# A change to a kernel

A Trainium2 kernel in raw Bass. Each change is traced through the code before it is run; then its result is given, and at the end why.

## The inputs

From the reference program:

~~~python
D_MODEL = 1024
BATCH = 1
SEQ = 256
DEPTH = 2
DEC_BATCH = 8
DEC_SEQ = 8
PAST_LEN = 1024
PAGE_SIZE = 128
N_MIXERS = 2
N_GDN_LAYERS = (DEPTH + 1) // 2
N_NSA_LAYERS = DEPTH // 2
RMS_EPS = 1e-6
GDN_QK_HEADS = 8
GDN_V_HEADS = 16
GDN_DK = 128
GDN_DV = 128
GDN_QK_DIM = GDN_QK_HEADS * GDN_DK
GDN_V_DIM = GDN_V_HEADS * GDN_DV
GDN_CONV_CH = 2 * GDN_QK_DIM + GDN_V_DIM
GDN_CONV_W = 4
GDN_CHUNK = 64
GDN_PROJ = GDN_CONV_CH + GDN_V_DIM + 2 * GDN_V_HEADS
NSA_HEADS = 16
NSA_KV_GROUPS = 4
NSA_GROUP_SIZE = NSA_HEADS // NSA_KV_GROUPS
NSA_DH = 64
NSA_Q_DIM = NSA_HEADS * NSA_DH
NSA_KV_DIM = NSA_KV_GROUPS * NSA_DH
NSA_N_KV = 6
NSA_N_GATES = 3
NSA_PROJ = NSA_Q_DIM + NSA_N_KV * NSA_KV_DIM + NSA_N_GATES * NSA_HEADS
CMP_STRIDE = 16
CMP_LEN = 2 * CMP_STRIDE
CMP_HIDDEN = 256
SEL_BLOCK = 64
SEL_TOPN = 8
WINDOW = 512
NSA_Q_BLOCK = 64
NEG_INF = -1e30
FORCE_SCORE = 1e9
D_FF = 2816
FFN_CONV_W = 3
kernel_name = "hybrid_gdn_nsa_convffn_step"
~~~

The reference program's inputs, by name, type and shape:

~~~text
x_prompt: float32 [1, 256, 1024]
x_sample: float32 [8, 8, 1024]
cache_nsa_kv: float32 [1, 80, 128, 4, 4, 64]
cache_nsa_win: float32 [1, 8, 512, 2, 4, 64]
state_gdn_s: float32 [1, 8, 16, 128, 128]
state_gdn_conv: float32 [1, 8, 3, 4096]
state_ffn_conv: float32 [2, 8, 2, 2816]
page_table: int32 [8, 8]
gdn_norm: float32 [1, 1024]
gdn_w_in: float32 [1, 1024, 6176]
gdn_conv_w: float32 [1, 4, 4096]
gdn_a_log: float32 [1, 16]
gdn_dt_bias: float32 [1, 16]
gdn_out_norm: float32 [1, 128]
gdn_w_out: float32 [1, 2048, 1024]
nsa_norm: float32 [1, 1024]
nsa_w_in: float32 [1, 1024, 2608]
nsa_cmp_pe: float32 [1, 2, 32, 64]
nsa_cmp_w1: float32 [1, 2, 32, 64, 256]
nsa_cmp_w2: float32 [1, 2, 256, 64]
nsa_w_out: float32 [1, 1024, 1024]
ffn_norm: float32 [2, 1024]
ffn_w_up: float32 [2, 1024, 5632]
ffn_conv_w: float32 [2, 3, 2816]
ffn_w_down: float32 [2, 2816, 1024]
final_norm: float32 [1024]
~~~

## The kernel

This version passes the check below. Parts that the changes do not touch are left out, as marked.

~~~python
from contextlib import ExitStack
import numpy as np
import concourse.bass as bass
from concourse import mybir
ALU = mybir.AluOpType
ACT = mybir.ActivationFunctionType
F32 = mybir.dt.float32
F32R = mybir.dt.float32r
I32 = mybir.dt.int32
AX = mybir.AxisListType
P = 128
D = 1024
KD = D // P
TP, NB, TQ = 256, 8, 8
# ... lines 15 to 35 left out
STRIDE, CLEN, CHID = 16, 32, 256
NSUB = PAST // STRIDE
NCMP = NSUB - 1
PSUB = TP // STRIDE
PCMP = PSUB - 1
SELB, TOPN = 64, 8
# ... lines 42 to 61 left out
def constants():
    parts, where, at = [], {}, 0
# ... lines 64 to 116 left out
    for s in range(NB):
        ok = (k[None, :] // TQ == s) & (k[None, :] % TQ <= t[:, None] % TQ)
# ... lines 119 to 135 left out
        self.sem, self.order, self.at, self.first = sem, order, 0, len(order) if lag else 1 if loop else 0
        self.index = {name: n for n, name in enumerate(order)}
        assert len(self.index) == len(order)
    def step(self, name):
        assert self.order[self.at] == name, (name, self.order[self.at])
        self.at = (self.at + 1) % len(self.order)
        return 1
    def count(self, name, it=0):
        return it * len(self.order) + self.index[name] + 1 + self.first
    def all_before(self, it, extra=0):
        return it * len(self.order) + extra + self.first
class Space:
    def __init__(self, low, high, cut, size):
        self.low, self.high, self.cut, self.size, self.at = low, high, cut, size, 0
    def take(self, *dims, parts=P, off=None):
        n = int(np.prod(dims))
        if off is None:
            off = self.at
            self.at += n
        assert off + n <= self.size and (off >= self.cut or off + n <= self.cut), (off, n)
        ap = self.high[0:parts, off - self.cut:off - self.cut + n] if off >= self.cut else self.low[0:parts, off:off + n]
        return shaped(ap, dims)
# ... lines 158 to 164 left out
def build(nc, ins, outs, where, base_cols):
    ctx = ExitStack()
    with ctx:
        def sem(name):
            return ctx.enter_context(nc.semaphore(name))
        def steps(name, order, loop=False, lag=False):
            return Steps(sem(name), order, loop, lag)
# ... lines 172 to 176 left out
        psum = ctx.enter_context(nc.psum_tensor("psum", [P, 8, 512], F32))
        space = Space(sbuf_low, sbuf_high, cut, size)
# ... lines 179 to 188 left out
        ident, ones = const("ident"), const("ones")
# ... lines 190 to 205 left out
        xpg_at = space.at = cut
# ... lines 207 to 241 left out
        space.at = phase
# ... lines 243 to 255 left out
        for half in range(2):
# ... lines 257 to 274 left out
        def pe_start(pe):
# ... lines 276 to 290 left out
            pe.wait_ge(act_steps.sem, act_steps.count("g5"))
            turn(8)
            pe.wait_ge(rows_in, 16 * 7)
            pe.wait_ge(dve_steps.sem, dve_steps.count("g6"))
# ... lines 295 to 297 left out
            pe.wait_ge(act_steps.sem, act_steps.count("g7"))
# ... lines 299 to 310 left out
        def act_start(act):
# ... lines 312 to 320 left out
            for k in range(KD):
                act.wait_ge(dve_steps.sem, dve_steps.count(f"scaled{k}"))
                act.copy(hT_rounded[:, k, :], g_low(k)).then_inc(x_hi, 1)
# ... lines 324 to 328 left out
        def dve_start(dve):
# ... lines 330 to 336 left out
            def add_squares(c):
                sq = hT[:, :, CHUNKS[c]]
                dve.wait_ge(act_steps.sem, act_steps.count(f"square{c}"))
                dve.tensor_tensor(sq[:, 0:4], sq[:, 0:4], sq[:, 4:8], ALU.add).then_inc(dve_steps.sem, dve_steps.step(f"half{c}"))
                dve.wait_ge(dve_steps.sem, dve_steps.count(f"half{c}"))
# ... lines 342 to 355 left out
            dve.wait_ge(dve_steps.sem, dve_steps.count("g6"))
# ... lines 357 to 437 left out
        def stream(sp, name, source, only=None):
# ... lines 439 to 460 left out
        def high_part(act, name, i, j, kn, free=False):
# ... lines 462 to 466 left out
            act.copy(dst[:, 0:kn * P], slot(w)[:, 0:kn * P]).then_inc(hi_done, 1)
# ... lines 468 to 548 left out
        space.at = phase
        qkv = space.take(NCT, T)
        z = space.take(VH, T)
        core = space.at
# ... lines 553 to 585 left out
        def act_gdn_in(act):
# ... lines 587 to 590 left out
            def copy_rows(g):
                act.wait_ge(tails_turned, g + 1)
                act.copy(conv_rows[:, 1024 * g:1024 * g + 1024].rearrange("p (a b) -> p a b", a=2), psum[0:27, 4:6, :]).then_inc(rows_copied, 1)
            act.wait_ge(small_in, 16 * 4)
            act.copy(w_ab_hi, w_ab).then_inc(ab_split, 1)
# ... lines 596 to 613 left out
            for j in range(NCT, 48):
# ... lines 615 to 618 left out
                act.activation(z[:, j - NCT, :], bank("gdn_in", u, l)[:, 0:T], ACT.Silu).then_inc(lane_free[l], 1)
# ... lines 620 to 624 left out
        def pool_gdn_in(pool):
            pool.wait_ge(S1["act"].sem, S1["act"].count("g8"))
# ... lines 627 to 645 left out
        space.at = core
        rows4 = space.take(4, T, parts=VH)
        gtok = space.take(3, 4, VH)
# ... lines 649 to 681 left out
        def dve_gates(dve):
            dve_steps, act_steps = S4["dve"], S4["act"]
            dve.memset(gtok, 0.0).then_inc(dve_steps.sem, dve_steps.step("pad"))
# ... lines 685 to 690 left out
            dve.tensor_scalar(gx[0], gx[0], 1.0, None, ALU.add).then_inc(dve_steps.sem, dve_steps.step("den"))
            dve.wait_ge(dve_steps.sem, dve_steps.count("den"))
# ... lines 693 to 723 left out
            dve.tensor_copy(gtok[:, 0:2], turned[:, 0:2]).then_inc(dve_steps.sem, dve_steps.step("tok"))
            dve.tensor_copy(gtok[TS:P, 2, C_N, :], turned[TS:P, 2, C_N, :])
            dve.tensor_copy(gtok[0:TS, 2], turned[0:TS, 2]).then_inc(dve_steps.sem, dve_steps.step("toks"))
        def pe_gates(pe):
# ... lines 728 to 734 left out
            def spread(j):
                if j >= 4:
                    pe.wait_ge(dve_steps.sem, dve_steps.count(f"out{j - 4}"))
                pe.matmul(psum[:, j % 4, 0:T], ident[0:VH, j:j + 1].to_broadcast([VH, P]), inv_qk, start=True, stop=True).then_inc(
# ... lines 739 to 748 left out
            pe.matmul(psum[TS:P, 5, at:at + VH], gx[1][:, TP:T], ident[0:VH, 0:VH], start=True, stop=True).then_inc(S4["pe"].sem, S4["pe"].step("turned"))
            pe_bias_products(pe)
        space.at = scratch
# ... lines 752 to 778 left out
        both = lambda names: [f"{x}{h}" for x in names for h in range(2)]
# ... lines 780 to 792 left out
        at = idle_at
# ... lines 794 to 797 left out
        TURNED = 3
# ... lines 799 to 880 left out
        def hidden_part(pe, u, v, m, t, half):
            if t == 0 and half == 0:
                pe.wait_ge(C["act"].sem, C["act"].count(f"c{m}", u))
            blocks = turned[m % TURNED].rearrange("p (x n) -> p x n", x=8)[:, :, half:half + NCMP]
# ... lines 885 to 917 left out
        def hidden_silu(act, u, v, t):
            act.wait_ge(C["pe"].sem, C["pe"].count("h0" if t == 0 else "u7", u))
            act.wait_ge(C["pe"].sem, C["pe"].count("o", u - 1))
            act.activation(cmp_hid[t], psum[:, H_BANK[t], 0:4 * NC2], ACT.Silu, bias=pe_bias[:, 2 * v + t:2 * v + t + 1]).then_inc(C["act"].sem, C["act"].step(f"h{t}"))
# ... lines 922 to 943 left out
        def pe_core_pair(pe, i, v):
# ... lines 945 to 975 left out
            for k in range(1, SMALL):
                blocks_of = [(h, c) for h in range(2) for c in range(3 if k < 3 else 2)]
                for name, bank, a, b, ready in (("cp", B_BANK[0], at_c, X_c, "x0" if k == 1 else f"cy{k - 1}"), ("cx", B_BANK[1], Y_c, P_c, f"cp{k}")):
                    pe.wait_ge(dve_steps.sem, dve_steps.count(ready, i))
                    pe.matmul(psum[0:32, bank, 4 * P - 8:4 * P], compact[1 if name == "cp" else 3][:, 0:32], ident[:, 0:8], start=True, stop=True)
                    for h, c in blocks_of:
                        for q in range(4):
                            r = slice(32 * q, 32 * q + 32)
# ... lines 984 to 1017 left out
            for h in range(2):
                pe.wait_ge(act_steps.sem, act_steps.count(f"v{h}", i))
                pe.wait_ge(dve_steps.sem, dve_steps.count(f"p{LEVELS - 1}{h}", i))
                for u in range(3):
                    last = pe.transpose(psum[:, A_BANK[h], u * P:(u + 1) * P], hd[h]["v"][:, u * P:(u + 1) * P], ident)
# ... lines 1023 to 1035 left out
            for h in range(2):
# ... lines 1037 to 1039 left out
                pe.matmul(psum[:, A_BANK[h], 0:P], d["Y"][:, 0:P], d["R"][:, 0, :], start=True, stop=True)
                last = pe.matmul(psum[0:TS, A_BANK[h], P:2 * P], d["Y"][0:TS, TP:T], d["R"][0:TS, 2, :], start=True, stop=True)
# ... lines 1042 to 1052 left out
                pe.matmul(psum[:, B_BANK[h], P:2 * P], kS[:, P:2 * P], d["S"][:, 0, :], start=True, stop=True).then_inc(pe_steps.sem, pe_steps.step(f"ks1{h}"))
            fill(24, 26)
            for h in range(2):
                d = hd[h]
                pe.wait_ge(dve_steps.sem, dve_steps.count(f"r1{h}", i))
                pe.matmul(psum[:, B_BANK[h], 2 * P:3 * P], d["Y"][:, P:2 * P], d["R"][:, 1, :], start=True, stop=True).then_inc(pe_steps.sem, pe_steps.step(f"v1{h}"))
# ... lines 1059 to 1071 left out
            for h in range(2):
# ... lines 1073 to 1076 left out
                for x, b in ((0, A_BANK[h]), (1, B_BANK[h])):
                    r = slice(32 * x, 32 * x + 32)
# ... lines 1079 to 1081 left out
        def act_core(act):
# ... lines 1083 to 1088 left out
            act.copy(bias_rows, psum[:, 6, 0:CHID]).then_inc(bias_act, 1)
            act.wait_ge(bias_pe, 2)
            act.copy(pe_bias, psum[:, 4, 0:4]).then_inc(bias_act, 1)
# ... lines 1092 to 1097 left out
        def take(act, i, x):
            if x == "k":
                return act.copy(kS[:, 0:T], one(qkv[:, bass.ds(QKH + i, 1), :]))
            return act.copy(qS, one(qkv[:, bass.ds(i, 1), :]))
        def act_core_pair(act, g, i, v):
# ... lines 1103 to 1105 left out
            for h in range(2):
                act.copy(hd[h]["v"][:, 0:T], one(qkv[:, bass.ds(2 * QKH + 2 * i + h, 1), :])).then_inc(act_steps.sem, act_steps.step(f"v{h}"))
            act.wait_ge(pe_steps.sem, pe_steps.count("ktok", i))
            act.copy(ktok, psum[:, B_BANK[1], 0:W3].rearrange("p (u c) -> p u c", u=3)).then_inc(act_steps.sem, act_steps.step("ktok"))
# ... lines 1110 to 1119 left out
            for h in range(2):
                for u in range(3):
                    last = act.activation(hd[h]["kdec"][:, u, :], ktok[:, u, :], ACT.Copy, scale=gtok[:, u, C_E, bass.ds(2 * i + h, 1)])
# ... lines 1123 to 1125 left out
            for h in range(2):
                act.wait_ge(pe_steps.sem, pe_steps.count(f"vtok{h}", i))
                for u in range(3):
                    r = P if u < 2 else TS
                    last = act.activation(hd[h]["R"][0:r, u, :], psum[0:r, A_BANK[h], u * P:(u + 1) * P], ACT.Copy,
                                          scale=gtok[0:r, u, C_B, bass.ds(2 * i + h, 1)])
                last.then_inc(act_steps.sem, act_steps.step(f"r{h}"))
            for h in range(2):
                act.wait_ge(pe_steps.sem, pe_steps.count(f"ks{h}", i))
                act.activation(hd[h]["vn"][TS:P, 2, :], psum[TS:P, B_BANK[h], 3 * P:4 * P], ACT.Copy,
                               scale=gtok[TS:P, 2, C_N, bass.ds(2 * i + h, 1)]).then_inc(act_steps.sem, act_steps.step(f"qs{h}"))
            copy_turned_rows(act, i, 6)
            copy_turned_rows(act, i, 7)
            for h in range(2):
                act.wait_ge(pe_steps.sem, pe_steps.count(f"o{h}", i))
                act.copy(one(o_heads[:, bass.ds(2 * i + h, 1), :]), psum[:, A_BANK[h], 0:T]).then_inc(act_steps.sem, act_steps.step(f"o{h}"))
# ... lines 1142 to 1147 left out
        def rows_of(dve, i, h):
            return dve.tensor_scalar(row_src[h], rows4[:, 0:2, :], ident[0:VH, bass.ds(2 * i + h, 1)], None, ALU.mult)
        def dve_core(dve):
# ... lines 1151 to 1159 left out
            for h in hd:
                dve.tensor_copy(h["qkd"][TS:P, TP:T], ident[TS:P, TS:P]).then_inc(pads, 1)
            col = lambda parts, u, c, i, h: gtok[0:parts, u, c, bass.ds(2 * i + h, 1)]
            with dve.Fori(0, QKH) as i:
# ... lines 1164 to 1179 left out
                    dve.tensor_tensor(hd[h]["at"][:, 0:TP], psum[:, GQ_BANK, 0:TP], hd[h]["dec"][:, 0:TP], ALU.mult)
                    dve.tensor_tensor(hd[h]["at"][:, TP:T], psum[:, A_BANK[0], G_COLS], hd[h]["dec"][:, TP:T], ALU.mult).then_inc(dve_steps.sem, dve_steps.step(f"at1{h}"))
                dve.wait_ge(dve_steps.sem, dve_steps.count("at11", i))
                for q in range(4):
                    r = slice(32 * q, 32 * q + 32)
# ... lines 1185 to 1196 left out
                    dve.tensor_tensor(hd[h]["at"][:, 0:T], hd[h]["at"][:, 0:T], hd[h]["bts"][:, 0:T], ALU.mult).then_inc(dve_steps.sem, dve_steps.step(f"at2{h}"))
# ... lines 1198 to 1230 left out
                        dve.tensor_tensor(pair(hd[h]["P"][:, 0:n]), pair(psum[:, A_BANK[h], 0:n]),
                                          const(f"level{k}").unsqueeze(1).to_broadcast([P, 2, P]), ALU.mult).then_inc(dve_steps.sem, dve_steps.step(f"p{k}{h}"))
# ... lines 1233 to 1238 left out
                for h in range(2):
                    dve.wait_ge(pe_steps.sem, pe_steps.count(f"ks{h}", i))
                    dve.wait_ge(act_steps.sem, act_steps.count(f"r{h}", i))
                    dve.scalar_tensor_tensor(out=hd[h]["R"][0:TS, 2, :], in0=psum[0:TS, B_BANK[h], 3 * P:4 * P], scalar=col(TS, 2, C_N, i, h),
                                                    in1=hd[h]["R"][0:TS, 2, :], op0=ALU.mult, op1=ALU.add).then_inc(dve_steps.sem, dve_steps.step(f"rs{h}"))
# ... lines 1244 to 1250 left out
                    dve.tensor_copy(hd[h]["S"][:, 0, :], psum[:, B_BANK[h], 0:P]).then_inc(dve_steps.sem, dve_steps.step(f"s1{h}"))
                for h in range(2):
                    dve.wait_ge(pe_steps.sem, pe_steps.count(f"ks1{h}", i))
                    dve.scalar_tensor_tensor(out=hd[h]["R"][:, 1, :], in0=psum[:, B_BANK[h], P:2 * P], scalar=col(P, 1, C_N, i, h),
                                                    in1=hd[h]["R"][:, 1, :], op0=ALU.mult, op1=ALU.add).then_inc(dve_steps.sem, dve_steps.step(f"r1{h}"))
# ... lines 1256 to 1262 left out
                    dve.scalar_tensor_tensor(out=hd[h]["S"][:, 1, :], in0=hd[h]["S"][:, 0, :], scalar=hd[h]["egc"][:, TP - 1:TP],
                                                    in1=psum[:, B_BANK[h], 3 * P:4 * P], op0=ALU.mult, op1=ALU.add).then_inc(dve_steps.sem, dve_steps.step(f"s2{h}"))
# ... lines 1265 to 1300 left out
        space.at = scratch
# ... lines 1302 to 1304 left out
        S6 = dict(pe=steps("gate_norm_pe", [f"sum{g}" for g in range(8)] + [f"wide{j}" for j in range(VH)]),
                  act=steps("gate_norm_act", [f"sq{g}" for g in range(8)] + ["root"]),
                  dve=steps("gate_norm_dve", [f"gated{g}" for g in range(4)] + ["inv"] + [f"out{j}" for j in range(VH)]))
        o_hi = rounded("gated_high", o_heads)
        o_lo = rounded("gated_low", z)
        def act_gate_norm(act):
# ... lines 1311 to 1318 left out
            for j in range(VH):
                act.wait_ge(S6["dve"].sem, S6["dve"].count(f"out{j}"))
                act.copy(o_hi[:, j, :], z[:, j, :]).then_inc(x_hi, 1)
# ... lines 1322 to 1324 left out
        def pe_gate_norm(pe):
# ... lines 1326 to 1332 left out
            for j in range(VH):
                if j >= 4:
                    pe.wait_ge(S6["dve"].sem, S6["dve"].count(f"out{j - 4}"))
                pe.matmul(psum[:, SPREAD_BANKS[j % 4], 0:T], ident[0:VH, j:j + 1].to_broadcast([VH, P]), inv16, start=True, stop=True).then_inc(
                    S6["pe"].sem, S6["pe"].step(f"wide{j}"))
        def dve_gate_norm(dve):
# ... lines 1339 to 1341 left out
            for g in range(4):
                gate, o = z[:, 4 * g:4 * g + 4, :], o_heads[:, 4 * g:4 * g + 4, :]
                dve.scalar_tensor_tensor(out=gate, in0=o, scalar=out_norm, in1=gate, op0=ALU.mult, op1=ALU.mult).then_inc(
# ... lines 1345 to 1368 left out
        def ffn_stage(l, norm, next_norm):
# ... lines 1370 to 1378 left out
            rows = space.take(FF, parts=18, off=dead)
# ... lines 1380 to 1386 left out
            tap_done = steps(f"ffn{l}_first_tap", [f"tap{u}" for u in range(NFT)])
            silu_done = steps(f"ffn{l}_silu", [f"silu{u}" for u in range(NFT)])
            conv_done = steps(f"ffn{l}_conv", [x for u in range(NFT) for x in conv_steps(f"{u}", FP)])
            product_done = steps(f"ffn{l}_product", [f"product{u}" for u in range(NFT)])
# ... lines 1391 to 1398 left out
            def pe(eng):
                def unit(i, j, from_tile=None):
                    multiply_unit(eng, up, i, j, tile, h_high, lambda k: low_rounded[:, k, :], KD, from_tile=from_tile)
                def turn_tail(i, j, done):
# ... lines 1403 to 1405 left out
                    ins_ = eng.transpose(psum[0:nt, 4, j * P:(j + 1) * P], tails[:, j, 0:nt], ident)
# ... lines 1407 to 1427 left out
            def act(eng):
# ... lines 1429 to 1434 left out
                def hidden_high(u):
                    eng.wait_ge(product_done.sem, product_done.count(f"product{u}"))
                    eng.copy(hidden_hi[:, u, :], hid[:, u, :]).then_inc(x_hi, 1)
                def copy_rows(g, n):
                    eng.wait_ge(tails_turned, g + 1)
                    eng.copy(rows[:, 512 * g:512 * g + n * P], psum[0:nt, 4, 0:n * P]).then_inc(rows_copied, 1)
# ... lines 1441 to 1519 left out
            return dict(pe=pe, act=act, dve=dve, pool=pool, source=source)
        def nsa_stages():
# ... lines 1522 to 1534 left out
            ckT_p = space.take(2, PCMP)
            cv_p = space.take(KV_DIM, parts=PCMP)
# ... lines 1537 to 1551 left out
            out_lo = rounded("o_low", space.take(KD, T, off=att_at))
            w_gate_hi = space.take(KD, 3 * HEADS, off=after_rows_s + KD * T)
            assert after_rows_s + KD * (T + 3 * HEADS) <= hi_at
            w_gate_lo, w_gate_hi = rounded("w_gate_low", w_gate), rounded("w_gate_high", w_gate_hi)
            out_hi = rounded("o_high", space.take(KD, T, off=after_rows_s))
            gate_scaled = sem("gates_scaled")
            gate_done, wg_in, gate_split = sem("gates_product"), sem("gate_columns_in"), sem("gate_columns_split")
            K_SEL, V_SEL, K_WIN, V_WIN = (slice(x * KV_DIM, (x + 1) * KV_DIM) for x in (2, 3, 4, 5))
# ... lines 1560 to 1583 left out
            def act_in(act):
                act.wait_ge(wg_in, 16)
                act.copy(w_gate_hi, w_gate).then_inc(gate_split, 1)
# ... lines 1587 to 1599 left out
                        if l == 0 and n + 2 < 10:
                            low_part(dve, "nsa_in", n + 2, KD * 2)
                dve.wait_ge(gate_done, 1)
                dve.tensor_tensor(gates48, psum[0:48, 6, 0:T], rinv[0:48, :], ALU.mult).then_inc(gate_scaled, 1)
            def load_w1_again(pool, v):
                pool.dma_start(w1_again[v], ins["nsa_cmp_w1"][0, v].rearrange("s d h -> (s d) h").rearrange("(c p) h -> p c h", p=P)).then_inc(w1_again_in[v], 16)
            def pool_in(pool):
                pool.wait_ge(unit_done, UNITS["nsa_in"][0])
                pool.dma_start(w_gate, ins["nsa_w_in"][0].rearrange("(k p) n -> p k n", p=P)[:, :, Q_DIM + NKV * KV_DIM:]).then_inc(wg_in, 16)
                pool.dma_start(att, ins["tables"][:, base_cols:base_cols + n_tab]).then_inc(att_in, 16)
                pool.dma_start(w2, ins["nsa_cmp_w2"][0].rearrange("v (t p) d -> p (v t) d", p=P)).then_inc(att_in, 16)
                load_w1_again(pool, 0)
                pool.wait_ge(gate_split, 1)
                pool.tensor_tensor(w_gate_lo, w_gate, w_gate_hi, ALU.subtract).then_inc(gate_split, 1)
                pool.wait_ge(att_in, 32)
            space.at = work
            rows_at = after_rows_s - NKV * KV_DIM
            assert rows_at + 16 * CHID <= after_rows_s + KD * T
            w1_again = [space.take(16, CHID, off=rows_at), space.take(16, CHID)]
            sub = space.take(2, 8, 4 * PSUB)
            after_sub = space.at
            k_sel = space.take(NPG, KV_DIM)
            k_win = space.take(WIN // P, KV_DIM)
            after_k = space.at
            k_in, kw_in = sem("sample_k_in"), sem("sample_k_window_in")
            kv_rows = ins["cache_nsa_kv"].rearrange("l g s c j d -> (l g) s (c j d)")
            win_rows = ins["cache_nsa_win"].rearrange("l b (t p) c j d -> (l b) p t (c j d)", p=P)
            def load_keys(pool, it, pages_free=None, window_free=None):
                pages = [pool.value_load(pages_sb[0:1, bass.ds(NPG * it + g, 1)], min_val=0, max_val=NPOOL - 1) for g in range(NPG)]
                if pages_free is not None:
                    pages_free()
                for g in range(NPG):
                    src = kv_rows[bass.ds(pages[g], 1)].rearrange("o s c -> (o s) c")
                    pool.dma_start(k_sel[:, g, :], src[:, K_SEL]).then_inc(k_in, 16)
                w = win_rows[bass.ds(it, 1)].rearrange("o p t c -> (o p) t c")
                if window_free is not None:
# ... lines 1636 to 1645 stand in the diff
            def pe_rows(pe):
# ... lines 1647 to 1672 stand in the diff
                    for t in range(2):
                        h0 = 64 * (g % 2)
                        last = pe.matmul(psum[h0:h0 + DH, 0, (g // 2) * PCMP:(g // 2 + 1) * PCMP], w2[:, t, :],
                                         hid_p[:, 0, t * 60 + g * PCMP:t * 60 + (g + 1) * PCMP], start=(t == 0), stop=(t == 1))
                last.then_inc(pe_steps.sem, pe_steps.step("ok"))
                pe.wait_ge(act_steps.sem, act_steps.count("hv"))
                for g in range(4):
                    for t in range(2):
# ... lines 1681 to 1692 stand in the diff
                    for g in range(4):
                        for s2 in range(2):
                            if s2 == (kind == "act"):
                                src = kvT[64 * (g % 2):64 * (g % 2) + DH, 2 * kv + g // 2, 0:TP].rearrange("p (n m s) -> p m n s", m=8, s=2)[:, :, :, s2]
                                dst = sub[64 * s2:64 * s2 + DH, kv, :, g * PSUB:(g + 1) * PSUB]
                                (eng.tensor_copy if kind == "dve" else eng.copy)(dst, src).then_inc(R[kind].sem, R[kind].step(f"sub{n}"))
                                n += 1
            def act_rows(act):
                act_steps, pe_steps = R["act"], R["pe"]
# ... lines 1702 to 1718 stand in the diff
                sub_copies(dve, "dve")
                dve.wait_ge(act_steps.sem, act_steps.count("gexp"))
                dve.tensor_scalar(gates48, gates48, 1.0, None, ALU.add).then_inc(dve_steps.sem, dve_steps.step("den"))
                dve.wait_ge(dve_steps.sem, dve_steps.count("den"))
                dve.reciprocal(gates48, gates48).then_inc(dve_steps.sem, dve_steps.step("gate"))
                for n, (tb, rows, q) in enumerate(groups):
                    if n % 2 == 0:
                        dve.wait_ge(pe_steps.sem, pe_steps.count(f"g{n}"))
                        dve.tensor_copy(rows_dst(tb, rows, q), psum[0:rows, n % 4, :]).then_inc(dve_steps.sem, dve_steps.step(f"g{n}"))
                dve.wait_ge(pe_steps.sem, pe_steps.count("gt"))
                gt = psum[:, 4, 0:3 * 48].rearrange("p (a b) -> p a b", a=3)
                for t in range(2):
                    for h in range(2):
                        dve.tensor_copy(gate_pairs[:, h].rearrange("p (g r t c) -> p g r t c", g=2, r=4, t=2)[:, :, :, t, :],
                                        gt[:, t, :].rearrange("p (g h r c) -> p g h r c", g=2, h=2, r=4)[:, :, h])
                dve.tensor_copy(gate_p[0:TS, 2, :], gt[0:TS, 2, :]).then_inc(dve_steps.sem, dve_steps.step("gtok"))
                dve.wait_ge(dve_steps.sem, dve_steps.count("gtok"))
                dve.tensor_tensor(gate_wide, gate_p[0:TS, 2, :].unsqueeze(1).to_broadcast([TS, NB, 48]),
                                         const("tok_seq", TS).unsqueeze(2).to_broadcast([TS, NB, 48]), ALU.mult).then_inc(dve_steps.sem, dve_steps.step("gwide"))
                dve.wait_ge(pe_steps.sem, pe_steps.count("gw"))
                dve.tensor_tensor(gate_pick, psum[:, 5, 0:NB * 48].rearrange("p (b c) -> p b c", b=NB),
                                         table("own_head").unsqueeze(1).to_broadcast([P, NB, 48]), ALU.mult).then_inc(dve_steps.sem, dve_steps.step("gpick"))
                dve.wait_ge(dve_steps.sem, dve_steps.count("gpick"))
                dve.tensor_reduce(gate_s, gate_pick.rearrange("p b (h c) -> p b c h", c=3), AX.X, ALU.add).then_inc(dve_steps.sem, dve_steps.step("gsum"))
                dve.wait_ge(pe_steps.sem, pe_steps.count("ok"))
                dve.tensor_copy(ckT_p, psum[:, 0, 0:2 * PCMP].rearrange("p (a b) -> p a b", a=2)).then_inc(dve_steps.sem, dve_steps.step("k"))
                dve.wait_ge(pe_steps.sem, pe_steps.count("ov"))
                dve.tensor_copy(cv_p, psum[0:PCMP, 1, 0:KV_DIM]).then_inc(dve_steps.sem, dve_steps.step("v"))
            def pool_rows(pool):
                load_w1_again(pool, 1)
                pool.dma_start(ckT, ck_dram).then_inc(cmp_in, 16)
                pool.dma_start(cv, cv_dram).then_inc(cmp_in, 16)
                pool.wait_ge(R["dve"].sem, R["dve"].count("g8"))
                pool.wait_ge(R["act"].sem, R["act"].count("g7"))
                kvp = outs["kv_rows_prompt"].rearrange("l b (t p) c g d -> p (l b t) (c g d)", p=P)
                wp = outs["win_prompt"].rearrange("l b (t p) c g d -> p (l b t) (c g d)", p=P)
                pool.dma_start(kvp, rows_p[:, :, 0:4 * KV_DIM]).then_inc(stored, 16)
                pool.dma_start(wp, rows_p[:, :, 4 * KV_DIM:]).then_inc(stored, 16)
                pool.dma_start(outs["kv_rows_sample"].rearrange("l b q c g d -> (l b q) (c g d)"), rows_s[:, 0:4 * KV_DIM]).then_inc(stored, 16)
# ... lines 1758 to 1763 left out
            o_tok = space.take(2, 2, Q_DIM // 2, off=ring_at + 2 * SLOT)
            o_parts = space.take(2, 6, DH, off=ring_at + 2 * SLOT + 2 * Q_DIM)
# ... lines 1766 to 1769 left out
            p0, sc_p, mx_p, sm_p, c_p = space.take(2, 2 * P), space.take(2, 2 * PCMP), space.take(2, 6), space.take(2, 6), space.take(2, 6)
# ... lines 1771 to 1776 left out
            kT = space.take(2, PAST, off=dead)
            pT = space.take(12, P, off=dead + 2 * PAST)
            assert dead + 2 * PAST + 12 * P <= base_cols
            kTw = space.take(2, WIN, off=xpg_at)
            q2 = space.take(2, 32, off=xpg_at + 2 * WIN)
            pc = space.take(2, 2 * P, off=xpg_at + 2 * WIN + 64, parts=PCMP)
            assert xpg_at + 2 * WIN + 64 + 4 * P <= xpg_at + 2 * (GP + TP + NB * (GP + TQ)) * 2 + 8 * 27
# ... lines 1784 to 1801 left out
            A = dict(pe=steps("ahead_pe", ["t0", "t1", "cmp", "t2", "pc", "ir", "t3", "is", "t4", "t5"]),
                     act=steps("ahead_act", ["q", "t0", "t1", "ecmp", "t2", "t3", "t4", "t5", "cv"]),
                     dve=steps("ahead_dve", ["scmp", "mcmp", "icmp", "pcmp", "pc", "ir", "is", "gt", "eq", "eqe", "gte", "rank", "pen"]))
            M = dict(pe=steps("mixed_pe", ["sa", "win", "sel", "ptw", "ta", "pts", "ptn", "oa", "sb", "ocmp", "o", "tb", "ob", "ot"], lag=True),
                     act=steps("mixed_act", ["ea", "ewin", "ptw", "esel", "p0", "pc", "pts", "eb", "p1", "q"], lag=True),
                     dve=steps("mixed_dve", ["s00", "s01", "sc0", "sc1", "m0", "mc", "swin", "swn", "mwin", "ssel", "ssn", "spen", "msel", "pv",
                                             "inva", "ca", "ptn", "mula", "reda", "s10", "s11", "m1", "inv", "c", "invb", "cb", "mul", "red",
                                             "mulb", "redb", "oT0", "oT1"], lag=True))
            AO = dict(pe=steps("prompt_out_pe", [f"g{n}" for n in range(4)]),
                      dve=steps("prompt_out_dve", ["g0", "g2"]), act=steps("prompt_out_act", ["g1", "g3"]))
# ... lines 1812 to 1816 left out
            def stream_mixed(sp):
# ... lines 1818 to 1846 left out
                sp.wait_ge(AO["pe"].sem, AO["pe"].count("g3"))
# ... lines 1848 to 1860 left out
            def pe_turn_keys(pe, n, it, first=False):
# ... lines 1862 to 1868 left out
                for j in range(4):
                    src = k_sel[:, 4 * (n % 2) + j, :] if n < 4 else k_win[:, j, :]
                    gp = n // 2 if n < 4 else n - 4
                    last = pe.transpose(psum[:, b, j * P:(j + 1) * P], src[:, gp * P:(gp + 1) * P], ident)
                last.then_inc(A["pe"].sem, A["pe"].step(f"t{n}"))
            def act_turn_keys(act, n, it, first=False):
                act.wait_ge(A["pe"].sem, A["pe"].count(f"t{n}", it))
                dst = kT[:, n // 2, 512 * (n % 2):512 * (n % 2 + 1)] if n < 4 else kTw[:, n - 4, :]
                act.copy(dst, psum[:, FIRST_BANKS[n] if first else T_BANK_K, :]).then_inc(A["act"].sem, A["act"].step(f"t{n}"))
            def pe_compressed_scores(pe, it):
                for g in range(GROUPS):
                    lo = slice(64 * (g % 2), 64 * (g % 2) + DH)
                    last = pe.matmul(psum[32 * g:32 * g + 32, Y_BANK, 0:NCMP], q2[lo, g // 2, :], ck_now[lo, g // 2, :], start=True, stop=True)
                last.then_inc(A["pe"].sem, A["pe"].step("cmp"))
            def pe_turn_compressed(pe, it):
                pe.wait_ge(A["dve"].sem, A["dve"].count("pcmp", it))
                pe.transpose(psum[:, Z_BANK, 0:P], sc_wide, ident).then_inc(A["pe"].sem, A["pe"].step("pc"))
# ... lines 1886 to 1911 left out
            def pe_mixed_part(pe, i, gp, last=False):
                ps, ds, as_ = M["pe"], M["dve"], M["act"]
                it = i + 1
                rows_of = [slice(64 * h, 64 * h + DH) for h in range(2)]
                head_cols = lambda x, h: slice(x.start + (2 * gp + h) * DH, x.start + (2 * gp + h + 1) * DH)
                group_rows = [slice(32 * g, 32 * g + 32) for g in range(GROUPS)]
# ... lines 1918 to 1921 left out
                def sequence_outputs(c0, pieces):
                    for n, (p_of, v_of) in enumerate(pieces):
                        for g in range(GROUPS):
                            done = pe.matmul(psum[group_rows[g], X_BANK[2], c0:c0 + DH], p_of(group_rows[g]), v_of(slice(g * DH, (g + 1) * DH)),
# ... lines 1926 to 1932 left out
                for t in range(2):
                    for h in range(2):
# ... lines 1935 to 1937 left out
                        done = pe.matmul(psum[:, P_BANK[h], 256 + 16 * t:256 + 16 * t + PCMP], qs[rows_of[h], t * P:(t + 1) * P], ckT_p[rows_of[h], gp, :], start=True, stop=True)
# ... lines 1939 to 1951 left out
                for j in range(4):
                    done = pe.transpose(psum[:, X_BANK[2], j * P:(j + 1) * P], sw[:, j * P:(j + 1) * P], ident)
# ... lines 1954 to 1956 left out
                for h in range(2):
                    b = psum[:, P_BANK[h], :]
                    for x in range(2):
                        pe.transpose(b[:, x * P:(x + 1) * P], s0[:, h, x, :], ident)
                        done = pe.transpose(b[0:PCMP, (2 + x) * P:(3 + x) * P], sc_p[:, h, x * PCMP:(x + 1) * PCMP], ident)
# ... lines 1962 to 1964 left out
                for j in range(8):
                    done = pe.transpose(psum[:, X_BANK[j // 4], (j % 4) * P:(j % 4 + 1) * P], ss[:, j * P:(j + 1) * P], ident)
                done.then_inc(ps.sem, ps.step("pts"))
                pe.transpose(psum[0:TS, Z_BANK, 0:P], ss[:, PAST:], ident)
                pe.transpose(psum[0:TS, Z_BANK, P:2 * P], sw[:, WIN:], ident).then_inc(ps.sem, ps.step("ptn"))
# ... lines 1970 to 1998 left out
                for h in range(2):
                    for x in range(2):
                        for y in range(2):
                            done = pe.transpose(psum[:, P_BANK[h], (2 * x + y) * P:(2 * x + y + 1) * P], s1[:, h, x, y * P:(y + 1) * P], ident)
# ... lines 2003 to 2018 left out
                pe.transpose(psum[:, Z_BANK, 0:P], o_wide, ident).then_inc(ps.sem, ps.step("ot"))
            def act_take_q(act, it):
                act.copy(ck_now, ckT[:, :, bass.ds(NCMP * it, NCMP)])
                done = act.copy(q2.rearrange("p a (r q) -> p (a r) q", r=4), qT[:, :, bass.ds(TP + TQ * it, TQ)])
                done.then_inc(A["act"].sem, A["act"].step("q"))
            def act_take_values(act, it):
                act.copy(cv_now, one(cv[:, bass.ds(it, 1), :])).then_inc(A["act"].sem, A["act"].step("cv"))
# ... lines 2026 to 2044 left out
            def act_take_pair(act, it):
                return act.copy(qs, one(qT[:, bass.ds(it, 1), 0:TP]))
            def act_mixed_part(act, i, last=False):
# ... lines 2048 to 2052 left out
                for h in range(2):
                    for x in range(2):
                        exponent(s0[:, h, x, :], h, 1 + x)
                        done = exponent(sc_p[:, h, x * PCMP:(x + 1) * PCMP], h, 3 * x)
# ... lines 2057 to 2065 left out
                act.copy(pT[:, 8:12, :], psum[:, X_BANK[2], :].rearrange("p (a b) -> p a b", a=4)).then_inc(as_.sem, as_.step("ptw"))
# ... lines 2067 to 2069 left out
                act.copy(p0, psum[:, P_BANK[0]:P_BANK[1] + 1, 0:2 * P]).then_inc(as_.sem, as_.step("p0"))
                act.copy(pc, psum[0:PCMP, P_BANK[0]:P_BANK[1] + 1, 2 * P:4 * P]).then_inc(as_.sem, as_.step("pc"))
# ... lines 2072 to 2074 left out
                act.copy(pT[:, 0:8, :].rearrange("p (y a) b -> p y (a b)", y=2), psum[:, X_BANK[0]:X_BANK[1] + 1, :]).then_inc(as_.sem, as_.step("pts"))
# ... lines 2076 to 2085 left out
                act.copy(p1, psum[:, P_BANK[0]:P_BANK[1] + 1, :]).then_inc(as_.sem, as_.step("p1"))
# ... lines 2087 to 2108 left out
            def dve_rank(dve, it):
                a = A["dve"]
                dve.wait_ge(a.sem, a.count("is", it))
                other = imp.unsqueeze(1).to_broadcast([P, n14, n14])
                this = imp.unsqueeze(2).to_broadcast([P, n14, n14])
                dve.tensor_tensor(cmpg, other, this, ALU.is_gt).then_inc(a.sem, a.step("gt"))
                dve.tensor_tensor(cmpe, other, this, ALU.is_equal).then_inc(a.sem, a.step("eq"))
                dve.wait_ge(a.sem, a.count("eq", it))
                dve.tensor_tensor(cmpe, cmpe, table("earlier", n14), ALU.mult).then_inc(a.sem, a.step("eqe"))
# ... lines 2118 to 2139 left out
            def dve_mixed_part(dve, i, gp, last=False):
# ... lines 2141 to 2149 left out
                for h in range(2):
                    dve.scalar_tensor_tensor(out=sc_p[:, h].rearrange("p (a b) -> p a b", a=2), in0=table("cdist", 2), scalar=slopes[h],
                                             in1=psum[:, P_BANK[h], 256:288].rearrange("p (a b) -> p a b", a=2)[:, :, 0:PCMP], op0=ALU.mult, op1=ALU.add).then_inc(ds.sem, ds.step(f"sc{h}"))
# ... lines 2153 to 2167 left out
                blocks = ss[:, SELB:SELB * (1 + n14)].rearrange("p (a b) -> p a b", a=n14)
                dve.tensor_tensor(blocks, blocks, pen.unsqueeze(2).to_broadcast([P, n14, SELB]), ALU.add).then_inc(ds.sem, ds.step("spen"))
# ... lines 2170 to 2172 left out
                dve.tensor_tensor(sc_p, sc_p, table("cvalid").unsqueeze(1).to_broadcast([P, 2, 2 * PCMP]), ALU.mult).then_inc(ds.sem, ds.step("pv"))
# ... lines 2174 to 2197 left out
                gate = one(gate_s[:, bass.ds(i, 1), :])
                dve.tensor_copy(cc[:, 0:1], gate[:, 0:1])
                dve.tensor_tensor(cc[:, 1:3], sm[:, 1:3], gate[:, 1:3], ALU.mult).then_inc(ds.sem, ds.step("c"))
# ... lines 2201 to 2229 left out
            out_blocks = [(tb, half) for tb in range(2) for half in range(2)]
            def pe_prompt_out(pe):
                pe.wait_ge(M["dve"].sem, M["dve"].count("redb", LAST))
                for n, (tb, half) in enumerate(out_blocks):
                    for j in range(4):
                        g, r2 = 2 * half + j // 2, j % 2
                        c0 = (4 * (g // 2) + 2 * r2) * DH
                        last = pe.transpose(psum[:, n, j * P:(j + 1) * P], o_tok[:, tb, g % 2, c0:c0 + P], ident)
                    last.then_inc(AO["pe"].sem, AO["pe"].step(f"g{n}"))
            def prompt_out(eng, kind):
                for n, (tb, half) in enumerate(out_blocks):
                    if n % 2 == (kind == "act"):
                        eng.wait_ge(AO["pe"].sem, AO["pe"].count(f"g{n}"))
                        (eng.tensor_copy if kind == "dve" else eng.copy)(
                            hT[:, 4 * half:4 * half + 4, tb * P:(tb + 1) * P], psum[:, n, :].rearrange("p (a b) -> p a b", a=4)).then_inc(AO[kind].sem, AO[kind].step(f"g{n}"))
            def act_out(act):
                high_part(act, "nsa_out", 0, 0, KD * 2)
                for k in range(KD):
                    act.copy(out_hi[:, k, :], hT[:, k, :]).then_inc(x_hi, 1)
# ... lines 2249 to 2280 left out
            return dict(stream_in=stream_in,
# ... lines 2282 to 2286 left out
        def final_stage():
# ... lines 2288 to 2291 left out
            y_rows = [slice(0, P), slice(P, TP), slice(T - P, T)]
            inv_rows = conv_y[0][:, 0:3]
            s = dict(pe=steps("y_turned", [f"x{k}" for k in range(KD - 1)] + ["sums", f"x{KD - 1}"]),
                     dve=steps("y_copied_dve", ["inverse", "g1", "g3", "g5"]), act=steps("y_copied_act", ["root", "g0", "g2", "g4"]))
            def pe_turn(pe, k):
                pe.wait_ge(x_hi, SPLITS["final"][0] + k + 1)
                for tb in range(3):
                    last = pe.transpose(psum[:, Y_BANK[2 * tb + k // 4], (k % 4) * P:(k % 4 + 1) * P], hT[:, k, y_rows[tb]], ident)
# ... lines 2300 to 2306 left out
            def copy(eng, kind):
                for n in range(6):
                    if n % 2 == (kind == "dve"):
                        dst, src = y[:, n // 2, 512 * (n % 2):512 * (n % 2) + 512], psum[:, Y_BANK[n], :]
                        scale = inv_rows[:, n // 2:n // 2 + 1]
                        ins_ = eng.tensor_scalar(dst, src, scale, None, ALU.mult) if kind == "dve" else eng.activation(dst, src, ACT.Copy, scale=scale)
                        ins_.then_inc(s[kind].sem, s[kind].step(f"g{n}"))
            def act(eng):
# ... lines 2315 to 2318 left out
                copy(eng, "act")
            def dve(eng):
# ... lines 2321 to 2324 left out
                copy(eng, "dve")
# ... lines 2326 to 2336 left out
            return dict(pe=pe, pe_turn=pe_turn, act=act, dve=dve, pool=pool)
# ... lines 2338 to 2349 left out
        xw_low = space.take(KD, T, off=phase)
# ... lines 2351 to 2545 left out
~~~

## The check

Each version is built for the chip and then run in the instruction-level simulator with its race detector on. The run must end, and the outputs must be finite and agree with the reference within bounds. A version can fail by a data race, a semaphore race, a deadlock, NaN or inf, wrong values, a read of memory that it has not written, or a refusal by the build. The simulator fills memory that was never written with NaN and refuses most reads of bytes that still belong to an earlier tile.

## Change 1, to the kernel above

~~~diff
--- before.py
+++ after.py
@@ -1636,10 +1636,11 @@
                     window_free()
                 pool.dma_start(k_win, w[:, :, 0:KV_DIM]).then_inc(kw_in, 16)
             hid_p = space.take(2, 2 * 4 * PCMP, off=xpg_at)
+            z_rows = space.take(2, CHID, off=xpg_at + 2 * 2 * 4 * PCMP)
             groups = [(tb, rows, q) for tb, rows in ((0, P), (1, P), (2, TS)) for q in range(3)]
-            R = dict(pe=steps("rows_pe", ["hk"] + [f"g{n}" for n in range(9)] + ["gt", "gw", "hv", "ok", "ov"]),
+            R = dict(pe=steps("rows_pe", ["zk"] + [f"g{n}" for n in range(9)] + ["hk", "gt", "gw", "zv", "hv", "ok", "ov"]),
                      dve=steps("rows_dve", [f"sub{n}" for n in range(8)] + ["den", "gate", "g0", "g2", "g4", "g6", "g8", "gtok", "gwide", "gpick", "gsum", "k", "v"]),
-                     act=steps("rows_act", [f"sub{n}" for n in range(8)] + ["gexp", "hk", "g1", "g3", "g5", "g7", "hv"]))
+                     act=steps("rows_act", [f"sub{n}" for n in range(8)] + ["gexp", "zk", "g1", "g3", "g5", "g7", "hk", "zv", "hv"]))
             same_q = table("same_q")
             def rows_dst(tb, rows, q):
                 return (rows_p[:, tb, 512 * q:512 * (q + 1)] if tb < 2 else rows_s[:, 512 * q:512 * (q + 1)])
@@ -1647,26 +1648,38 @@
                 pe_steps, dve_steps, act_steps = R["pe"], R["dve"], R["act"]
                 def hidden_rows(kv, name):
                     pe.wait_ge(w1_again_in[kv], 16)
+                    for m in range(8):
+                        for half in range(2):
+                            last = pe.matmul(psum[64 * half:64 * half + 64 - half, 6 + kv, 0:CHID], sub[:, kv, m, half:4 * PSUB],
+                                             w1_again[kv][:, 8 * half + m, :], start=(m == 0), stop=(m == 7))
+                    last.then_inc(pe_steps.sem, pe_steps.step(name))
+                def hidden_columns(kv, rows_name, name):
+                    pe.wait_ge(act_steps.sem, act_steps.count(rows_name))
                     for t in range(2):
-                        blocks = lambda m, half: sub[:, kv, m, :].rearrange("p (x n) -> p x n", x=4)[:, :, half:half + PCMP]
-                        last = hidden_products_again(pe, kv, t, psum[:, 6 + kv, t * 60:(t + 1) * 60], blocks)
+                        for half in range(2):
+                            r = slice(64 * half, 64 * half + 64 - half)
+                            pick = ident[r, 64 * half:64 * half + 64].rearrange("p (x n) -> p x n", x=4)[:, :, 0:PCMP]
+                            last = pe.matmul(psum[:, 6 + kv, CHID + t * 60:CHID + (t + 1) * 60], z_rows[r, kv, t * P:(t + 1) * P], pick,
+                                             start=(half == 0), stop=(half == 1))
                     last.then_inc(pe_steps.sem, pe_steps.step(name))
                 pe.wait_ge(dve_steps.sem, dve_steps.count("sub7"))
                 pe.wait_ge(act_steps.sem, act_steps.count("sub7"))
-                hidden_rows(0, "hk")
+                hidden_rows(0, "zk")
                 for n, (tb, rows, q) in enumerate(groups):
                     if n >= 4:
                         pe.wait_ge((dve_steps if n % 2 == 0 else act_steps).sem, (dve_steps if n % 2 == 0 else act_steps).count(f"g{n - 4}"))
                     for j in range(4):
                         last = pe.transpose(psum[0:rows, n % 4, j * P:(j + 1) * P], kvT[:, 4 * q + j, tb * P:tb * P + rows], ident)
                     last.then_inc(pe_steps.sem, pe_steps.step(f"g{n}"))
+                hidden_columns(0, "zk", "hk")
                 pe.wait_ge(dve_steps.sem, dve_steps.count("gate"))
                 for tb, rows in ((0, P), (1, P), (2, TS)):
                     last = pe.transpose(psum[0:rows, 4, tb * 48:(tb + 1) * 48], gates48[:, tb * P:tb * P + rows], ident[0:48, 0:48])
                 last.then_inc(pe_steps.sem, pe_steps.step("gt"))
                 pe.wait_ge(dve_steps.sem, dve_steps.count("gwide"))
                 pe.matmul(psum[:, 5, 0:NB * 48], same_q[0:TS, :], gate_wide.rearrange("p b c -> p (b c)"), start=True, stop=True).then_inc(pe_steps.sem, pe_steps.step("gw"))
-                hidden_rows(1, "hv")
+                hidden_rows(1, "zv")
+                hidden_columns(1, "zv", "hv")
                 pe.wait_ge(act_steps.sem, act_steps.count("g7"))
                 pe.wait_ge(act_steps.sem, act_steps.count("hk"))
                 for g in range(4):
@@ -1681,12 +1694,6 @@
                         last = pe.matmul(psum[0:PCMP, 1, g * DH:(g + 1) * DH], hid_p[:, 1, t * 60 + g * PCMP:t * 60 + (g + 1) * PCMP],
                                          w2[:, 2 + t, :], start=(t == 0), stop=(t == 1))
                 last.then_inc(pe_steps.sem, pe_steps.step("ov"))
-            def hidden_products_again(pe, v, t, out, rhs):
-                for half in range(2):
-                    for m in range(8):
-                        last = pe.matmul(out, w1_again[v][:, 8 * half + m, t * P:(t + 1) * P], rhs(m, half),
-                                         start=(half == 0 and m == 0), stop=(half == 1 and m == 7))
-                return last
             def sub_copies(eng, kind):
                 n = 0
                 for kv in range(2):
@@ -1702,17 +1709,25 @@
                 def silu_rows(kv, name):
                     act.wait_ge(pe_steps.sem, pe_steps.count(name))
                     for t in range(2):
-                        last = act.activation(hid_p[:, kv, t * 60:(t + 1) * 60], psum[:, 6 + kv, t * 60:(t + 1) * 60], ACT.Silu,
+                        last = act.activation(hid_p[:, kv, t * 60:(t + 1) * 60], psum[:, 6 + kv, CHID + t * 60:CHID + (t + 1) * 60], ACT.Silu,
                                               bias=pe_bias[:, 2 * kv + t:2 * kv + t + 1])
+                    last.then_inc(act_steps.sem, act_steps.step(name))
+                def copy_hidden_rows(kv, name):
+                    act.wait_ge(pe_steps.sem, pe_steps.count(name))
+                    for half in range(2):
+                        r = slice(64 * half, 64 * half + 64 - half)
+                        last = act.copy(z_rows[r, kv, :], psum[r, 6 + kv, 0:CHID])
                     last.then_inc(act_steps.sem, act_steps.step(name))
                 sub_copies(act, "act")
                 act.wait_ge(gate_scaled, 1)
                 act.activation(gates48, gates48, ACT.Exp, scale=-1.0).then_inc(act_steps.sem, act_steps.step("gexp"))
-                silu_rows(0, "hk")
+                copy_hidden_rows(0, "zk")
                 for n, (tb, rows, q) in enumerate(groups):
                     if n % 2:
                         act.wait_ge(pe_steps.sem, pe_steps.count(f"g{n}"))
                         act.copy(rows_dst(tb, rows, q), psum[0:rows, n % 4, :]).then_inc(act_steps.sem, act_steps.step(f"g{n}"))
+                silu_rows(0, "hk")
+                copy_hidden_rows(1, "zv")
                 silu_rows(1, "hv")
             def dve_rows(dve):
                 dve_steps, pe_steps, act_steps = R["dve"], R["pe"], R["act"]
~~~

### Trace

1. Hunks in order.
- Hunk 1 adds `z_rows = space.take(2, CHID, off=xpg_at + 2 * 2 * 4 * PCMP)` and reorders the step lists `rows_pe` and `rows_act`, with new names `zk` and `zv`.
- Hunk 2 rewrites `hidden_rows` into banks 6 and 7, columns 0:256. It adds `hidden_columns` into the same banks, columns 256:376, and moves `hk` behind the nine `g` groups.
- Hunk 3 deletes `hidden_products_again`.
- Hunk 4 moves the Silu reads to `CHID + t * 60`, adds `copy_hidden_rows`, and reorders ScalarE.

2. Shapes of `hidden_rows`. PSUB is 256/16 = 16 and PCMP is 15. The stationary `sub[:, kv, m, half:4 * PSUB]` has 128 partitions and 64 or 63 columns. The moving `w1_again[kv][:, 8 * half + m, :]` has 256 columns. Outputs are `psum[0:64]` and `psum[64:127]`, 256 fp32 wide. Partition starts 0 and 64 are legal column tiles, and the width fits in a bank.

3. Do the two interleaved groups clear each other's bits? The issue order is m=0 half 0 (start), m=0 half 1 (start), m=1 half 0, and so on to m=7. The Trainium skill's PSUM page puts the zero region at one bank times the quadrants written. Half 0 owns quadrants 0 and 1; half 1 owns 2 and 3 (63 columns round up to 64). At m=1 half 0 the bits are still set, so it adds. Both groups use all 128 array rows, so these pairs differ only in column tile, which may share a bank. No fault here.

4. Does the row selection give the old result? The old product at (x, n) used sub column 16x+n for half 0 and 16x+n+1 for half 1. Row 64+i of `z_rows` holds sub column i+1. `pick` takes identity columns 64·half + 16x + n with n below 15. For x=0, n=0, half 1, that is row 64, column 1. For x=2, n=7, it is row 103, column 40. For x=3, n=14, it is row 126, column 63, the last row written. Row 127 is never read. The values agree, and output column t·60+15x+n matches the Silu read.

5. Memory of `z_rows`. `hid_p` takes 240 elements at `xpg_at`, so `z_rows` spans 240 to 752. `kTw` later covers 0 to 1024, and ScalarE fills it only after PE steps `t4` and `t5`, which follow all of `pe_rows`. `copy_hidden_rows` writes exactly rows 0:64 and 64:127 before `hidden_columns` reads them, through `pe.wait_ge(act_steps.sem, act_steps.count(rows_name))`. Earlier tenants of words 240 to 752 are in lines left out, so nothing is concluded from them.

6. Is `w1_again[0]` overwritten sooner relative to its reads? It starts at `after_rows_s - NKV * KV_DIM`, apparently over `rows_s`, which g6, g7 and g8 fill. All reads of it now sit in `zk`, ahead of every `g` on PE. VectorE and ScalarE write `rows_s` only after PE steps g6 to g8. `hk` no longer touches it, so the late move is harmless.

7. Semaphore order and deadlock. PE issues zk, g0..g8, hk, gt, gw, zv, hv, ok, ov, as listed. ScalarE issues sub0..7, gexp, zk, g1, g3, g5, g7, hk, zv, hv, as listed: values 9 for gexp, 10 for zk, 14 for g7, 15 for hk, 16 for zv and 17 for hv, before any `first` offset. PE hk needs ScalarE zk, which needs PE zk; PE zv does not wait for ScalarE hk. The later PE waits for g7, hk and hv refer to instructions that can all run. No cycle appears.

8. ScalarE against PE in banks 6 and 7. PE returns to bank 6 only after ScalarE's zk copy is counted, and Silu reads after PE hk. For bank 7, zv and hv alternate in the same way. The `start=True` at t=1 clears bits of the finished t=0 group, and data stays. Those cross-engine pairs are ordered.

9. What of PE against itself in `hidden_columns`? At t=0 half 0, `z_rows[0:64, kv, 0:128]` with `pick` uses array rows 0 to 63. Half 1 uses partitions 64 to 126, array rows 64 to 127. Both write `psum[:, 6 + kv, 256:316]`, all four quadrants of one bank, with start and then accumulate. At t=1 the same pair writes 316:376. Nothing stands between them: the only wait is at the head of the function, and the only increment is on the last matmul.

10. Does queue order close step 9? The Trainium skill's tensor-engine page says matmuls in different row groups run concurrently, starting about 4 ns apart, though they start and end in order. The PSUM page says different row tiles may not access one bank at the same time, that software must order them, and that two such writes into one bank and quadrant raise a collision at four or more fp32 columns. Here there are 60 columns. In-order completion therefore does not separate the accesses.

11. Does other printed code do the same? `pe_compressed_scores` uses row tiles 0 and 64 into `Y_BANK`, but each group writes its own quadrant, `32 * g`. The prompt scores send row tile h to `P_BANK[h]`, separate banks. The removed `hidden_products_again` contracted over all 128 rows. The printed passing lines thus show no same-quadrant pair; whether the detector treats row tiles as this rule does is not shown.

12. Weighing. Shapes, values, step counts and buffer reuse hold. The one unordered pair is the half 0 and half 1 matmuls of `hidden_columns`, first met in bank 6 at `hk`, then in bank 7 at `hv`. By the chip's rule this is a PSUM bank conflict inside TensorE. The forecast is a race report there, with a substantial chance of a pass if the detector treats PE's queue order as sufficient.

Verdict before the run: it fails with a data race (chance of passing: 45 in 100).

### Result

The version failed with a data race.

~~~text
PsumBankConflict: PSUM bank conflict (core 0): PE WRITE(psum) and the earlier PE WRITE(psum) both use PSUM bank 6, partitions 0-31, and nothing orders them: the earlier instruction is PE instruction #6716 and engine PE is only synchronized with PE instructions through #6699. PSUM collision: two Tensor Engine matmuls from different row tiles (stationary operands at SBUF partitions 0 and 64, tiling mode 64x128) write the same PSUM bank quadrant (partitions 0-127 and 0-127) without ordering. The PE array runs different row tiles of one tiling mode concurrently; on trn2 this is NRT error 1004 (PSUM_COLLISION) at 4 or more fp32 columns per matmul and silently wrong sums at 1-2 columns.
Prior Instruction I-6758 :  PE Matmult wait:S[rows_act]>=10 out=[dt.float32@psum_set+3328:[[4096, 128], [1, 60]]] in=[dt.float32@sbuf_resident_set:[[22840, 64], [16, 4], [1, 15]], dt.float32@sbuf_stages_set+240:[[30232, 64], [1, 128]]] start_tensor_calc=True stop_tensor_calc=False tile_size=(64, 128) tile_position=(0, 0) 
Current Instruction I-6759 :  PE Matmult out=[dt.float32@psum_set+3328:[[4096, 128], [1, 60]]] in=[dt.float32@sbuf_resident_set+1461824:[[22840, 63], [16, 4], [1, 15]], dt.float32@sbuf_stages_set+1935088:[[30232, 63], [1, 128]]] start_tensor_calc=False stop_tensor_calc=True tile_size=(64, 128) tile_position=(64, 0) 
~~~

## Trying a fix

Steps 9 and 10 found it: I-6758 and I-6759 are the half 0 and half 1 matmuls of `hidden_columns(0, "zk", "hk")` at t=0, row tiles 0 and 64, bank 6. Both halves must share one row tile; the shared function mends bank 7 too.

~~~diff
--- before.py
+++ after.py
@@ -1658,5 +1658,5 @@
                     for t in range(2):
                         for half in range(2):
-                            r = slice(64 * half, 64 * half + 64 - half)
+                            r = slice(0, P - 1)
                             pick = ident[r, 64 * half:64 * half + 64].rearrange("p (x n) -> p x n", x=4)[:, :, 0:PCMP]
                             last = pe.matmul(psum[:, 6 + kv, CHID + t * 60:CHID + (t + 1) * 60], z_rows[r, kv, t * P:(t + 1) * P], pick,
~~~

Both matmuls now contract partitions 0 to 126 in one full-height row tile, so queue order suffices. The identity columns are zero outside their own half, so the sums stay the same; row 127, never written, stays unread. Counts and space totals do not change. The remaining risk is a fault the first one hid, such as an earlier or later user of the `z_rows` words or of columns 256:376 in lines left out. A pass is likely. Chance of passing: 88 in 100.

The patched version passed the check.

The run confirms that full-height contraction cures the fault in banks 6 and 7; it was not made on a chip. The patch adds no wait and gives up only the pairing of two 64-row tiles. "Both halves must share one row tile" is too strong: a semaphore wait at each change of row tile would also keep them apart, and so would separate banks, though the two partial sums would then have to be added afterwards. The printed lines show no other place to mend.

## Why change 1 failed

The rule is in the Trainium skill's PSUM page: different row tiles may not write one bank and quadrant at the same time, and software must order them. Before the change, `hidden_products_again` took `w1_again` and `sub` over all 128 partitions, so its accumulating matmuls shared one row tile and queue order was enough.

A chip would be harmed: at four or more fp32 columns the page gives `PSUM_COLLISION`, error 1004.

The trace in hindsight. Step 9 found the pair and step 10 supplied the rule that decides it. The result settles the doubt of steps 11 and 12: the checker does not accept PE queue order between row tiles of one tiling mode in one bank and quadrant. Step 4's finding that row 127 is never read also holds in the patched version, which stops at row 126. Step 5's claim that `t4` and `t5` "follow all of `pe_rows`" and step 6's "apparently over `rows_s`" rest on left-out lines. The later pairs, at `t` = 1 and in bank 7 for `hv`, have the same fault by the code; the failing run stopped before them. Step 12's "The one unordered pair" also misses half 1 at `t` = 0 followed by half 0 at `t` = 1: these are different row tiles in the same bank and quadrants, though in different columns, and nothing orders them either.

To carry over. When a contraction is split into accumulating matmuls whose stationary operands start at different partitions with fewer than 128 rows, check whether they write the same PSUM bank and quadrant in one tiling mode: queue order does not separate row tiles of one tiling mode.
